# Two-layer modulated transformer with MLA, retention, gated linear attention and routed experts

A Trainium2 kernel in Tile, and a series of changes to it. Each change is traced through the code, then its result is given.

The kernel runs two layers over four 128-row token tiles, each layer mixing three branches (MLA, retention and gated linear attention), followed by a feed-forward block and routed experts. Weights arrive on the SyncE queue into `raw`, are split by ScalarE and VectorE into an F32R pair `wh` and `wl`, and are multiplied against activations that are split the same way. PSUM is shared out as three `mm`, two `tr` and three `sc` banks, and large SBUF tiles share the nine `s8` slots of the first phase. Work put off with `s.later` is traced after a given number of `s.step()` calls, and `mod_chain` is a generator that computes modulation columns a little at a time. Tile orders every read behind the writes traced before it, so the order in which the Python code traces instructions decides what a read sees.

## The inputs

The reference program's inputs, by name, type and shape:

~~~text
x: float32 [1, 256, 1024]
c: float32 [1, 1024]
ctx: float32 [1, 256, 1024]
c_ctx: float32 [1024]
mod_w: float32 [2, 1024, 6144]
mod_b: float32 [2, 6144]
norm1_w: float32 [2, 1024]
norm2_w: float32 [2, 1024]
w_in: float32 [2, 1024, 6592]
mla_q_norm: float32 [2, 256]
mla_w_uq: float32 [2, 256, 768]
mla_kv_norm: float32 [2, 128]
mla_w_ukv: float32 [2, 128, 1024]
ret_decay_logit: float32 [2, 2, 4]
ret_norm_w: float32 [2, 512]
gla_w_gate: float32 [2, 2, 16, 256]
gla_b_gate: float32 [2, 2, 256]
gla_norm_w: float32 [2, 512]
w_branch: float32 [2, 3, 512, 1024]
w_out: float32 [2, 1024, 1024]
ffn_w_gate: float32 [1, 1024, 2816]
ffn_w_up: float32 [1, 1024, 2816]
ffn_w_down: float32 [1, 2816, 1024]
moe_router: float32 [1, 1024, 8]
moe_w_gate: float32 [1, 8, 1024, 2816]
moe_w_up: float32 [1, 8, 1024, 2816]
moe_w_down: float32 [1, 8, 2816, 1024]
final_norm_w: float32 [1024]
~~~

## The kernel

This version passes the check below. Parts that the changes do not touch are left out, as marked.

~~~python
from contextlib import ExitStack
import numpy as np
import concourse.bass as bass
import concourse.tile as tile
from concourse import mybir
F32 = mybir.dt.float32
F32R = mybir.dt.float32r
I32 = mybir.dt.int32
AF = mybir.ActivationFunctionType
OP = mybir.AluOpType
AX = mybir.AxisListType.X
D = 1024
KT = D // 128
CTX = 256
NT = 4
EPS = 1e-6
GRID_W = 64
IN_TOTAL = 6592
C_CQ, C_RQ, C_RK, C_RV, C_RG, C_GQ, C_GK, C_GV, C_GR, C_GZ, C_BG = (
    0, 416, 672, 928, 1440, 1952, 2208, 2464, 2976, 3488, 3520)
FF = 2816
NFT = FF // 128
NE = 8
MLA_SCALE = 96.0 ** -0.5
S1 = ((3, 2, 2), 5, 9)
S2 = ((16, 1, 1), 6, 1)
PARTS = {"S": (32,), "L": (64,), "M": (64, 32), "H": (128,), "B": (128, 32)}
KINDS = "LMSBMLMS"
SLOTS = {k: sum(v) for k, v in PARTS.items()}
OVER = "H"
GROUPS = [(0, 8), (8, 8), (16, 6)]
UNITS = [(p, g) for ps in ((0,), (1,), (2, 3), (4,), (5,), (6,), (7,)) for g in range(3) for p in ps]
AHEAD = 2
MODS = 16
GLUE = 100000
PACE = 2.05, 1.7, 1.65
def _constants():
# ... lines 38 to 40 left out
    def put(name, a):
        a = np.asarray(a, f).reshape(128, -1)
        off[name] = (sum(c.shape[1] for c in cols), a.shape[1])
        cols.append(a)
    put("ident", np.eye(128))
    def angles(pos, half):
        inv = (f(10000.0) ** (-np.arange(half, dtype=f) / f(half))).astype(f)
        ang = pos.astype(f)[:, None] * inv[None, :]
        return np.cos(ang).astype(f), np.sin(ang).astype(f)
# ... lines 50 to 69 left out
    def rng(lo, hi):
        return ((s_ > lo) & (s_ <= hi)).astype(f)
# ... lines 72 to 74 left out
    def rng2(lo, hi):
        return ((s_ >= lo) & (s_ < hi)).astype(f)
# ... lines 77 to 89 left out
    rank = np.empty(7)
    rank[sorted(range(7), key=lambda j: -SLOTS[KINDS[j + 1]])] = np.arange(7)
    put("rankat", np.broadcast_to(rank, (128, 7)))
    put("cap", np.broadcast_to([SLOTS[c] for c in KINDS], (128, 8)))
    put("elt", np.broadcast_to((e[None, :] < e[:, None]).reshape(1, 64), (128, 64)))
    return np.ascontiguousarray(np.concatenate(cols, 1)), off
CST, COFF = _constants()
class Cols:
    def __init__(s, t, c0):
        s.t, s.c0 = t, c0
    def __getitem__(s, i):
        p, n, c = i
        return s.t[p, n, c.start - s.c0:(512 if c.stop is None else c.stop) - s.c0]
class Kern:
# ... lines 104 to 108 left out
        s.queue, s.last_mm = [], None
    def t(s, pool, shape, dt=F32, tag=None, bufs=None):
        s.n += 1
        kw = {} if bufs is None else {"bufs": bufs}
        return pool.tile(list(shape), dt, name=f"{tag}_{s.n}", tag=tag, **kw)
    def ps(s, tag):
        return s.t(s.pp, [128, 512], F32, tag, s.psb[tag])
    def cst(s, name, shape=None):
        return s.cm[name]
    def consts(s, pool, names):
        o0 = COFF[names[0]][0]
        o1 = sum(COFF[names[-1]])
        c = s.t(pool, [128, o1 - o0], F32, "c_" + names[0], 1)
        s.nc.gpsimd.dma_start(c, s.A["cst"][:, o0:o1])
        for n in names:
            o, w = COFF[n]
            s.cm[n] = c[:, o - o0:o - o0 + w]
    def region(s, name, **kw):
        return s.tc.tile_pool(name=f"{name}{s.n}", bufs=1, reuse_waits="tile", **kw)
    def load(s, out, in_):
        s.last = s.nc.sync.dma_start(out, in_).ins
    def copy(s, eng, out, in_):
        if eng == "a":
            s.nc.scalar.copy(out, in_)
        else:
            s.nc.vector.tensor_copy(out, in_)
    def split(s, hi, lo, src):
        h = s.nc.scalar.copy(hi, src)
        l = s.nc.vector.tensor_tensor(lo, src, hi.bitcast(F32), OP.subtract)
        return h.ins, l.ins
    def weight(s, src, scale=None, more=None):
        a, b0 = src.shape[1], src.shape[2]
        b = b0 + (0 if more is None else more.shape[2])
        hi = s.t(s.ring, [128, a, b], F32R, "wh", s.rb[1])
        lo = s.t(s.ring, [128, a, b], F32R, "wl", s.rb[2])
        st = -(-a // s.rp)
        for k in range(0, a, st):
            n = min(st, a - k)
            raw = s.t(s.ring, [128, n, b], F32, "raw", s.rb[0])
            s.load(raw[:, :, :b0], src[:, k:k + n])
            if more is not None:
                s.load(raw[:, :, b0:], more[:, k:k + n])
            if scale is None:
                s.split(hi[:, k:k + n], lo[:, k:k + n], raw)
            else:
                for j in range(n):
                    f = scale[:, k + j:k + j + 1]
                    s.nc.scalar.mul(hi[:, k + j], raw[:, j], f)
                    s.nc.vector.scalar_tensor_tensor(lo[:, k + j], raw[:, j], f, hi[:, k + j].bitcast(F32),
                                                     OP.mult, OP.subtract)
        return hi, lo
# ... lines 160 to 164 left out
    def mmw(s, ps, items, first, last, wleft):
# ... lines 166 to 172 left out
        for i, (l, r) in enumerate(ops):
            s.last_mm = m(ps, l, r, start=first and i == 0, stop=last and i == len(ops) - 1).ins
    def later(s, n, f):
        s.queue.append([n, f])
    def step(s):
        for e in s.queue:
            e[0] -= 1
        s.flush(0)
# ... lines 181 to 194 left out
    def rsqrt(s, out, v, n):
        s.nc.vector.tensor_scalar(v, v, EPS, None, OP.add)
        s.nc.gpsimd.tensor_tensor(out, v, s.mhalf[:, :n], OP.pow)
    def small(s, n, tag="sm"):
        return s.t(s.cp, [128, n], F32, f"{tag}{n}", 6)
    def start(s):
# ... lines 201 to 207 left out
        s.vcol = cp.tile([128, 72], F32, name="vcol")
# ... lines 209 to 212 left out
        s.cond = cp.tile([128, KT, 2], F32, name="cond")
# ... lines 214 to 217 left out
        s.mhalf = cp.tile([128, 8], F32, name="mhalf")
        nc.gpsimd.memset(s.mhalf, -0.5)
        s.one = cp.tile([128, 1], F32, name="one")
        nc.gpsimd.memset(s.one, 1.0)
        s.vectors(nc.scalar, ("norm1_w", "norm2_w"))
    def vectors(s, q, names):
# ... lines 224 to 226 left out
        for name in names:
            a = s.A[name]
            n = int(np.prod(a.shape)) // 128
            if len(a.shape) == 2:
                a = a.rearrange("l (r p) -> (l r) p", p=128)
            else:
# ... lines 233 to 236 left out
        n = s.nrow - r0
        ps = s.ps("tr")
        nc.tensor.transpose(ps[:, :n], rows[:n], s.ident[:n, :n])
        nc.vector.tensor_copy(s.vcol[:, r0:r0 + n], ps[:, :n])
    def head_norms(s):
        s.vectors(s.nc.gpsimd, ("mla_q_norm", "mla_kv_norm", "ret_norm_w", "gla_norm_w"))
        s.hn = s.cp.tile([128, 16], F32, name="hn")
        r0 = s.vrow["ret_norm_w"][0]
        s.nc.vector.tensor_scalar(s.hn, s.vcol[:, r0:r0 + 16], 0.5, None, OP.mult)
    def vc(s, name, l, per):
        r = s.vrow[name][0] + l * per
        return s.vcol[:, r:r + per]
    def mod_start(s):
        nc = s.nc
        rows = s.t(s.sb, [96, 128], F32, "t2", s.nt2)
        nc.scalar.dma_start(rows, s.A["mod_b"].rearrange("l (r p) -> (l r) p", p=128))
        ps = s.ps("tr")
        nc.tensor.transpose(ps[:, :96], rows, s.ident[:96, :96])
        s.bcol = s.cp.tile([128, 2, 48], F32, name="bcol")
        nc.vector.tensor_copy(s.bcol, ps[:, :96].rearrange("p (l r) -> p l r", l=2))
        s.modc = [s.cp.tile([128, 48, 2], F32, name=f"modc{l}") for l in range(2)]
        nc.gpsimd.memset(s.modc[1], 0.0)
        s.mdone, s.mchain, s.mrun = (0, 0), s.mod_chain(), True
    def mod_load(s, raw, l, c, n):
        s.load(raw, s.A["mod_w"][l].rearrange("(k p) c -> p k c", p=128)[:, :, c * 128:(c + n) * 128])
        return l, c, n, raw
    def mod_mm(s, l, c, n, raw):
        nc = s.nc
        ps = s.ps("mm")
        w = n * 128
        for k in range(KT):
            j = 32 * (k % 4)
            nc.tensor.matmul(ps[j:j + 32, :w], s.cond32[:, k, :], raw[:, k, :], start=(k < 4), stop=(k >= 4))
        part = s.t(s.sb, [128, 512], F32, "t2", s.nt2)
        nc.scalar.copy(part[:, :w], ps[:, :w])
        return l, c, n, part
    def mod_fin(s, l, c, n, part):
        nc = s.nc
        pt = s.ps("mm")
        for b in range(n):
            nc.tensor.matmul(pt[:, 2 * b:2 * b + 2], part[:, b * 128:(b + 1) * 128], s.cst("sel2"),
                             start=True, stop=True)
        nc.vector.tensor_tensor(s.modc[l][:, c:c + n, :], pt[:, :2 * n].rearrange("p (b s) -> p b s", b=n),
                                s.bcol[:, l, c:c + n].unsqueeze(2).to_broadcast([128, n, 2]), OP.add)
    def mod_chain(s):
        nc = s.nc
        def load(l, c, q):
            raw = s.t(s.sb, [128, 2, 512], F32, "mraw", 1)
            s.load(raw, s.A["mod_w"][l].rearrange("(k p) c -> p k c", p=128)[:, 2 * q:2 * q + 2, c * 128:c * 128 + 512])
            return raw
        def sums(acc, raw, q, m):
            for j in range(2):
                k = 2 * q + j
                for st in range(m):
                    f = s.cond[:, k, st:st + 1]
                    if k == 0:
                        nc.scalar.mul(acc[:, st], raw[:, j], f)
                    else:
                        nc.vector.scalar_tensor_tensor(acc[:, st], raw[:, j], f, acc[:, st], OP.mult, OP.add)
        def rows(acc, m):
            ps = s.ps("mm")
            w = m * 128
            for b in range(4):
                nc.tensor.matmul(ps[32 * b:32 * b + 32, :w], s.one.to_broadcast([128, 32]), acc[:, :, b * 128:(b + 1) * 128],
                                 start=True, stop=True)
            part = s.t(s.sb, [128, 512], F32, "t2", s.nt2)
            nc.scalar.copy(part[:, :w], ps[:, :w])
            return part
        def cols(l, c, part, m):
            pt = s.ps("mm")
            for st in range(m):
                nc.tensor.transpose(pt[:, st * 128:(st + 1) * 128], part[:, st * 128:(st + 1) * 128], s.ident)
            nc.vector.tensor_tensor(s.modc[l][:, c:c + 4, :m],
                                    pt[:, :m * 128].rearrange("p (s b r) -> p b s r", s=m, r=32)[:, :, :, 0],
                                    s.bcol[:, l, c:c + 4].unsqueeze(2).to_broadcast([128, 4, m]), OP.add)
            s.mdone = (l, c + 4)
        todo = [(l, c) for l in range(2) for c in range(0, 48, 4) if (l, c) >= (0, 16)]
        raw = load(*todo[0], 0)
        fin = None
        for i, (l, c) in enumerate(todo):
            m = 1 if (l, c) >= (1, 16) else 2
            yield
            acc = s.t(s.mp, [128, m, 512], F32, "macc", 1)
            for q in range(4):
                if q:
                    yield
                sums(acc, raw, q, m)
                if (l, c, q) != (1, 44, 3):
                    raw = load(l, c, q + 1) if q < 3 else load(*todo[i + 1], 0)
                if fin:
                    cols(*fin)
                    fin = None
            yield
            fin = l, c, rows(acc, m), m
            if (l, c + 4) in ((1, MODS), (1, 48)):
                yield
                cols(*fin)
                fin = None
                yield "end"
    def tick(s):
        s.nw += 1
        if s.every and s.nw // s.every > (s.nw - 1) // s.every:
            s.trickle()
    def trickle(s):
        if s.mrun and next(s.mchain, "end") == "end":
            s.mrun = False
    def mod_until(s, l, c):
        while s.mdone < (l, c):
            next(s.mchain)
    def mod_scale(s, l, part, w, out=None, k0=0, k1=KT):
        out = s.t(s.cp, [128, KT, 2], F32, "cola", 2) if out is None else out
        n = k1 - k0
        s.nc.vector.scalar_tensor_tensor(out[:, k0:k1], s.modc[l][:, part * 8 + k0:part * 8 + k1], 1.0,
                                         w[:, k0:k1].unsqueeze(2).to_broadcast([128, n, 2]), OP.add, OP.mult)
        return out
    def mod_shift(s, l, part):
        return s.modc[l][:, part * 8:part * 8 + 8]
    def mod_rows(s, l, part, k, f=1.0, pool=None):
        nc = s.nc
        g = s.t(pool or s.rg, [128, 1024], F32, f"grow{k}", 1)
# ... lines 357 to 371 left out
    def norms(s, a, b, n1, n0):
        xn = {}
        class N:
            u = None
            @staticmethod
            def tile(t, x):
                if t % 2 == 0:
                    xt = s.s8(F32, (128, 2, 1024))
                    xn[t], xn[t + 1] = xt[:, 0], xt[:, 1]
                s.norm_xn(x, xn[t])
                if t == 1:
                    N.u = s.u_tiles()
                for j, n in enumerate((n1 if t == 1 else n0) if t % 2 else ()):
                    s.later(n, lambda k=2 * j: s.u_part(N.u, xn, a, b, t < 2, k))
            @staticmethod
            def rest():
                for k in range(0, KT, 2):
                    s.u_part(N.u, xn, a, b, 0, k)
        return N
    def u_tiles(s):
        return s.t(s.sb, [128, KT, 512], F32R, "uh", 1), s.t(s.sb, [128, KT, 512], F32R, "ul", 1)
    def u_part(s, u, xn, a, b, st, k0):
        nc = s.nc
        t0 = 0 if st else 2
        c = slice(t0 * 128, t0 * 128 + 256)
        ps = s.ps("tr")
        uf = s.t(s.sb, [128, 512], F32, "t2", s.nt2)
        for j in range(2):
            k, o = k0 + j, j * 256
            for t in range(2):
                nc.tensor.transpose(ps[:, o + t * 128:o + (t + 1) * 128],
                                    xn[t0 + t][:, k * 128:(k + 1) * 128], s.ident)
            if j == 0:
                nc.scalar.activation(uf[:, o:o + 256], ps[:, o:o + 256], AF.Identity, bias=b[:, k, st:st + 1],
                                     scale=a[:, k, st:st + 1])
            else:
                nc.vector.tensor_scalar(uf[:, o:o + 256], ps[:, o:o + 256], a[:, k, st:st + 1],
                                        b[:, k, st:st + 1], OP.mult, OP.add)
        s.split(u[0][:, k0:k0 + 2, c], u[1][:, k0:k0 + 2, c], uf.rearrange("p (k c) -> p k c", k=2))
    def pairs(s, chunks, jobs):
        kk = sum(c[3] for c in chunks)
        for j in range(0, len(jobs), 2):
            two = [(s.ps("mm"),) + job for job in jobs[j:j + 2]]
            i = 0
            for c in chunks:
                for ps, out, items, wleft, evac in two:
                    s.mmw(out(ps), items(c), i == 0, i + c[3] == kk, wleft)
                    if i + c[3] == kk:
                        evac(ps)
                        s.tick()
                    s.step()
                i += c[3]
    def nat(s, chunks, n, act, tiles, evac):
        jobs = []
        for t in tiles:
            a, b = n(t) if callable(n) else (0, n)
            def items(c, t=t, a=a, b=b):
                hi, lo, k0, nk = c
                sl = slice(t * 128, (t + 1) * 128)
                return [((act[0][:, k0 + k, sl], act[1][:, k0 + k, sl]), (hi[:, k, a:b], lo[:, k, a:b]))
                        for k in range(nk)]
            jobs.append((lambda ps, a=a, b=b: ps[:, a:b], items, False, lambda ps, t=t: evac(t, ps)))
        s.pairs(chunks, jobs)
    def cols(s, chunks, act, c0, evac):
        jobs = []
        for m in range(4):
            a = c0(m) if callable(c0) else c0
            def items(c, m=m, a=a):
                hi, lo, k0, nk = c
                sl = slice(m * 128, (m + 1) * 128)
                return [((hi[:, k, sl], lo[:, k, sl]), (act[0][:, k0 + k, a:512], act[1][:, k0 + k, a:512]))
                        for k in range(nk)]
            jobs.append((lambda ps, a=a: ps[:, a:], items, True, lambda ps, m=m: evac(m, ps)))
        s.pairs(chunks, jobs)
    def tra(s, chunks, m0, M, act, c0, c1, ps=None):
        ps = s.ps("mm") if ps is None else ps
        kk = sum(c[3] for c in chunks)
        i = 0
        for hi, lo, k0, nk in chunks:
            s.mmw(ps[:M, c0:c1], [((hi[:, k, m0:m0 + M], lo[:, k, m0:m0 + M]),
                                   (act[0][:, k0 + k, c0:c1], act[1][:, k0 + k, c0:c1])) for k in range(nk)],
                  i == 0, i + nk == kk, True)
            i += nk
        s.tick()
        return ps
    def wcols(s, w, c0, n, scale=None, more=None):
        K = w.shape[0] // 128
        v = w.rearrange("(k p) c -> p k c", p=128)
        step = min(K, max(1, 2048 // n))
        out = []
        for k0 in range(0, K, step):
            nk = min(step, K - k0)
            hi, lo = s.weight(v[:, k0:k0 + nk, c0:c0 + n], None if scale is None else scale[:, k0:k0 + nk],
                              more=more and v[:, k0:k0 + nk, more[0]:sum(more)])
            out.append((hi, lo, k0, nk))
        return out
    def rope(s, x, nh, w, half, cos, sin):
        nc = s.nc
        g = w // (2 * half)
        a = s.t(s.sb, [128, 512], F32, "t2", s.nt2)[:, :nh * w].rearrange("p (h w) -> p h w", h=nh)
        b = s.t(s.sb, [128, 512], F32, "t2", s.nt2)[:, :nh * w].rearrange("p (h w) -> p h w", h=nh)
        d = cos.shape[1]
        m = nh * w // d
        cb = cos.unsqueeze(1).to_broadcast([128, m, d])
        xm, am = (x, a) if m == nh else (v.rearrange("p h (g d) -> p (h g) d", d=d) for v in (x, a))
        nc.vector.tensor_tensor(am, xm, cb, OP.mult)
        for q in range(g):
            for y in range(2):
                o = slice(q * 2 * half + y * half, q * 2 * half + (y + 1) * half)
                i = slice(q * 2 * half + (1 - y) * half, q * 2 * half + (2 - y) * half)
                nc.vector.tensor_tensor(b[:, :, o], x[:, :, i],
                                        sin[:, o].unsqueeze(1).to_broadcast([128, nh, half]), OP.mult)
        nc.vector.tensor_tensor(x, a, b, OP.add)
    def s8(s, dt=F32, shape=(128, 4, 512)):
        return s.t(s.sb, shape, dt, "s8", s.ns8)
    def two(s, c0, dt=F32):
        if c0:
            b = s.s8(dt, (128, 2, 4, 512 - c0))
            return [Cols(b[:, i], c0) for i in range(2)]
        return [Cols(s.s8(dt), 0) for i in range(2)]
    def mla_in(s, l, u, TQ):
        nc, A = s.nc, s.A
        s.cqh = s.s8(F32R, (128, 3, 512))
        s.cql = s.s8(F32R, (128, 3, 512))
        s.kr, s.gz = [None] * NT, [None] * NT
        fold = MLA_SCALE
        def evac(t, ps):
            qq = t in TQ
            v, r = s.small(2), s.small(2)
            j = s.t(s.sb, [128, 512], F32, "t2", s.nt2)
            if qq:
                nc.scalar.activation(j[:, :256], ps[:, 0:256], AF.Square, scale=1.0 / 16.0, accum_out=v[:, 0:1])
            nc.scalar.activation(j[:, 256:384], ps[:, 256:384], AF.Square, scale=128.0 ** -0.5,
                                 accum_out=v[:, 1:2])
            lo = 0 if qq else 1
            s.rsqrt(r[:, lo:2], v[:, lo:2], 2 - lo)
            cn = s.t(s.sb, [128, 512], F32, "t2", s.nt2)
            if qq:
                nc.vector.tensor_scalar(cn[:, 0:256], ps[:, 0:256], r[:, 0:1], None, OP.mult)
            nc.vector.tensor_scalar(cn[:, 256:384], ps[:, 256:384], r[:, 1:2], None, OP.mult)
            both = s.t(s.sb, [128, 2, 32], F32, "kr", NT)
            kr, s.gz[t] = both[:, 0:1], both[:, 1]
            s.kr[t] = kr
            nc.scalar.copy(both.rearrange("p a b -> p (a b)"), ps[:, 384:448])
            if t >= 2:
                s.rope(kr, 1, 32, 8, s.cst("mcos")[:, (t - 2) * 32:(t - 1) * 32],
                       s.cst("msin")[:, (t - 2) * 32:(t - 1) * 32])
            def rest():
                pt = s.ps("tr")
                b0 = 0 if qq else 2
                for b in range(b0, 3):
                    nc.tensor.transpose(pt[:, b * 128:(b + 1) * 128], cn[:, b * 128:(b + 1) * 128], s.ident)
                sl = slice(t * 128, (t + 1) * 128)
                s.split(s.cqh[:, b0:3, sl], s.cql[:, b0:3, sl],
                        pt[:, b0 * 128:384].rearrange("p (b q) -> p b q", q=128))
            s.later(2, rest)
        ch = s.wcols(A["w_in"][l], 0, 416, more=(C_GZ, 32))
        s.nat(ch, 448, u, range(NT), evac)
    def mla_up(s, l, TQ):
        nc, A = s.nc, s.A
        wq = s.wcols(A["mla_w_uq"][l], 0, 768, s.vc("mla_q_norm", l, 2))
        wk = s.wcols(A["mla_w_ukv"][l], 0, 1024, s.vc("mla_kv_norm", l, 1))
        qT = [s.s8(F32, (96, 4, 512)) for _ in range(2)]
        kT = [s.s8(F32, (96, 4, 512)) for _ in range(2)]
        vv = s.s8()
        def turn(n, dst, sl):
            for g in range(2):
                pt = s.ps("tr")
                for h in range(4):
                    nc.tensor.transpose(pt[:96, h * 128:(h + 1) * 128], n[:, g * 4 + h, :], s.ident)
                s.copy("v" if g else "a", dst[g][:, :, sl], pt[:96].rearrange("p (h q) -> p h q", h=4))
        for t in range(NT):
            if t == 2:
                s.flush()
            sl = slice(t * 128, (t + 1) * 128)
            if t in TQ:
                qn = s.t(s.rg, [128, 8, 96], F32, "qn", 2)
                for h0, nh in ((0, 5), (5, 3)):
                    ps = s.ps("mm")
                    n = nh * 96
                    i = 0
                    for hi, lo, k0, nk in wq:
                        for k in range(nk):
                            s.mm3(ps[:, :n], (s.cqh[:, k0 + k, sl], s.cql[:, k0 + k, sl]),
                                  (hi[:, k, h0 * 96:h0 * 96 + n], lo[:, k, h0 * 96:h0 * 96 + n]), i == 0, i == 1)
                            i += 1
                    s.step()
                    s.copy("a", qn[:, h0:h0 + nh], ps[:, :n].rearrange("p (h d) -> p h d", d=96))
                if t >= 2:
                    s.rope(qn[:, :, 64:96], 8, 32, 8, s.cst("mcos")[:, (t - 2) * 32:(t - 1) * 32],
                           s.cst("msin")[:, (t - 2) * 32:(t - 1) * 32])
                s.later(2, lambda qn=qn, sl=sl: turn(qn, qT, sl))
            kn = s.t(s.rg, [128, 8, 96], F32, "qn", 2)
            hi, lo = wk[0][0], wk[0][1]
            hv = hi[:, 0].rearrange("p (h d) -> p h d", d=128)
            lv = lo[:, 0].rearrange("p (h d) -> p h d", d=128)
            cs = (s.cqh[:, 2, sl], s.cql[:, 2, sl])
            ps = s.ps("mm")
            s.mm3(ps, cs, (hv[:, :, 0:64], lv[:, :, 0:64]), True, True)
            s.step()
            s.copy("v", kn[:, :, 0:64], ps.rearrange("p (h d) -> p h d", d=64))
            nc.gpsimd.tensor_copy(kn[:, :, 64:96], s.kr[t].to_broadcast([128, 8, 32]))
            ps = s.ps("mm")
            s.mm3(ps, cs, (hv[:, :, 64:128], lv[:, :, 64:128]), True, True)
            s.step()
            s.copy("a", vv[:, t], ps)
            s.later(2, lambda kn=kn, sl=sl: turn(kn, kT, sl))
        s.flush()
        return qT, kT, vv
# ... lines 581 to 618 left out
    def silu_gate(s, l, c, o, u, TQ):
        nc = s.nc
        def evac(t, ps):
            th = s.t(s.sb, [128, 512], F32, "th", 4)
            nc.scalar.activation(th, ps, AF.Tanh, scale=0.5)
            nc.vector.scalar_tensor_tensor(th, th, 1.0, ps, OP.add, OP.mult)
            nc.vector.tensor_tensor(o[:, t], o[:, t], th, OP.mult)
        s.nat(s.wcols(s.A["w_in"][l], c, 512), 512, u, TQ, evac)
    def ret_in(s, l, u, TQ):
        nc, A = s.nc, s.A
        qkT = s.s8()
        def evac(t, ps):
            lo = 0 if t in TQ else 256
            x = s.t(s.sb, [128, 512], F32, "t2", s.nt2)
            s.copy("a", x[:, lo:], ps[:, lo:])
            if t >= 2:
                s.rope(x.rearrange("p (h d) -> p h d", d=64), 8, 64, 32,
                       s.cst("rcos")[:, (t - 2) * 32:(t - 1) * 32], s.cst("rsin")[:, (t - 2) * 64:(t - 1) * 64])
            def rest():
                pt = s.ps("tr")
                b0 = lo // 128
                for b in range(b0, 4):
                    nc.tensor.transpose(pt[:, b * 128:(b + 1) * 128], x[:, b * 128:(b + 1) * 128], s.ident)
                s.copy("v", qkT[:, b0:, t * 128:(t + 1) * 128], pt[:, lo:].rearrange("p (b q) -> p b q", q=128))
            s.later(3, rest)
        s.nat(s.wcols(A["w_in"][l], C_RQ, 512), lambda t: (0 if t in TQ else 256, 512), u, range(NT), evac)
        return qkT
    def ret_decay(s):
# ... lines 647 to 654 left out
        s.lg = s.cp.tile([128, 16], F32, name="rlg")
        nc.vector.scalar_tensor_tensor(s.lg, x, 0.0, e, OP.min, OP.subtract)
        s.lgn = s.cp.tile([128, 16], F32, name="rlgn")
        nc.vector.tensor_scalar(s.lgn, s.lg, -1.0, None, OP.mult)
        s.lg256 = s.cp.tile([128, 16], F32, name="rl256")
        nc.vector.tensor_scalar(s.lg256, s.lg, 256.0, None, OP.mult)
    def ret_D(s, l, h, ctx):
# ... lines 662 to 664 left out
        D = s.t(s.rg, [128, 512], F32, "D", 3)
# ... lines 666 to 677 left out
    def ret_core(s, l, qkT, rv, out, need_ctx):
# ... lines 679 to 681 left out
        for h in range(4):
# ... lines 683 to 697 left out
            O = s.ps("sc")
# ... lines 699 to 712 left out
            for t in range(T0, NT):
                sl = slice(t * 128, (t + 1) * 128)
                nc.vector.tensor_scalar(out[:, t, h * 128:(h + 1) * 128], O[:, sl], mv[:, t, 0:1], r[:, t:t + 1],
                                        OP.subtract, OP.mult)
    def yT(s, y, tiles):
        nc = s.nc
        yh, yl = s.two(tiles[0] * 128, F32R)
        def turn(t):
# ... lines 721 to 724 left out
            s.split(yh[:, :, sl], yl[:, :, sl], pt.rearrange("p (b q) -> p b q", q=128))
        for i, t in enumerate(tiles):
            s.later(2 + i, lambda t=t: turn(t))
        return yh, yl
    def gla_gate(s, l):
        nc, A = s.nc, s.A
        gzw = s.s8(F32, (33, 2, 512))
        gz, wg = gzw[:, 0], gzw[:, 1]
        nc.gpsimd.memset(gz[32:33], 1.0)
# ... lines 734 to 736 left out
        nc.gpsimd.dma_start(wg[32:33, :], A["gla_b_gate"][l].rearrange("d c -> (d c)").unsqueeze(0))
        pt = s.ps("tr")
        for t in range(NT):
            nc.tensor.transpose(pt[:32, t * 128:(t + 1) * 128], s.gz[t], s.ident)
        s.copy("a", gz[0:32], pt[0:32])
        return gzw
    def gla_in(s, l, u, TQ, gzw):
        nc, A = s.nc, s.A
        gz, wg = gzw[:, 0], gzw[:, 1]
        c0 = TQ[0] * 128
        la, e = s.s8(), s.s8()
        for t in range(NT):
            ps = s.ps("mm")
            nc.tensor.matmul(ps, gz[:, t * 128:(t + 1) * 128], wg, start=True, stop=True)
            nc.scalar.activation(e[:, t], ps, AF.Abs)
            nc.vector.tensor_scalar(la[:, t], ps, 0.0, None, OP.min)
        nc.scalar.activation(e, e, AF.Exp, scale=-1.0)
        nc.scalar.activation(e, e, AF.Ln, bias=1.0)
        nc.vector.tensor_tensor(la, la, e, OP.subtract)
        gqk = s.s8()
        def evac(m, ps):
            if m < 2:
                nc.scalar.mul(gqk[:, m, c0:], ps[:, c0:], 0.125)
            else:
                s.copy("a", gqk[:, m], ps)
        s.cols(s.wcols(A["w_in"][l], C_GQ, 512), u, lambda m: c0 if m < 2 else 0, evac)
        gv = s.s8()
        s.nat(s.wcols(A["w_in"][l], C_GV, 512), 512, u, range(NT), lambda t, ps: s.copy("a", gv[:, t], ps))
        return la, gqk, gv
    def gla_states(s):
        S = []
# ... lines 768 to 776 left out
    def gla_core(s, la, gqk, gv, out, need_ctx):
        nc = s.nc
        S = s.gla_states()
        order = {0: [0, 1, 2, 3], 1: [1, 0, 3, 2]}
        ver = [0, 0]
        seen = [0, 0]
        pre = {}
        def prep(t, d, q_on):
            r = []
            buf = s.s8(F32, (128, 2, 5, 128))
            for p in range(2):
                pa = s.ps("sc")
                w = 512 if q_on else 256
                nc.tensor.matmul(pa[:, :w], la[:, t, d * 256 + p * 128:d * 256 + (p + 1) * 128],
                                 s.cst(f"gm{d}")[:, :w], start=True, stop=True)
                ex = s.t(s.rg, [128, 5, 128], F32, "gex", 2)
                nc.scalar.activation(ex[:, :w // 128].rearrange("p a b -> p (a b)"), pa[:, :w], AF.Exp)
                sl = slice(t * 128, (t + 1) * 128)
                q, k = gqk[:, p, sl], gqk[:, 2 + p, sl]
                dec = s.t(s.sb, [128, 1], F32, "gdec", 8)
                e = 127 if d == 0 else 0
                nc.vector.tensor_copy(dec, ex[:, 0, e:e + 1])
                kk = buf[:, p, 0:2]
                qq = off = None
                if q_on:
                    nc.scalar.activation(ex[:, 4], pa[:, 256:384], AF.Exp, scale=-1.0)
                    qq = buf[:, p, 2:4]
                    nc.vector.tensor_tensor(qq, q.unsqueeze(1).to_broadcast([128, 2, 128]), ex[:, 0:3:2], OP.mult)
                    nc.vector.tensor_tensor(kk, k.unsqueeze(1).to_broadcast([128, 2, 128]), ex[:, 1:5:3], OP.mult)
                    off = buf[:, p, 4]
                    a, b = (slice(64, 128), slice(0, 64)) if d == 0 else (slice(0, 64), slice(64, 128))
                    nc.vector.tensor_tensor(off[:, a], q[:, a], ex[:, 3, a], OP.mult)
                    nc.vector.tensor_tensor(off[:, b], k[:, b], ex[:, 3, b], OP.mult)
                else:
                    nc.vector.tensor_tensor(kk[:, 0], k, ex[:, 1], OP.mult)
                r.append((qq, kk, off, dec))
            pre[t, d] = r
        def update(t, d):
            r = pre[t, d]
            pt = s.ps("tr")
            for p in range(2):
                nc.tensor.transpose(pt[:, p * 128:(p + 1) * 128], r[p][1][:, 0], s.ident)
            kn = s.t(s.rg, [128, 256], F32, "gkn", 2)
            s.copy("a", kn, pt[:, :256])
            pd = s.ps("sc")
            for p in range(2):
                nc.tensor.matmul(pd[:, p * 256:(p + 1) * 256], kn[:, p * 128:(p + 1) * 128],
# ... lines 824 to 836 left out
        def state(d):
            return None if seen[d] == 0 else [S[d][p][seen[d] % 2] for p in range(2)]
        def output(t, sts):
# ... lines 840 to 864 left out
            O = s.ps("sc")
# ... lines 866 to 908 left out
    def gates(s, l, i, half, u, c0):
        ths = []
        def evac(m, ps):
            th = s.t(s.sb, [128, 512], F32, "th", 4)
            s.nc.scalar.activation(th[:, c0:], ps[:, c0:], AF.Tanh, scale=0.5)
            ths.append(th)
        s.cols(s.wcols(s.A["w_in"][l], C_BG + i * 1024 + half * 512, 512), u, c0, evac)
        return ths
    def branch(s, l, i, half, y, u, z, c0, scale, ths):
        nc, A = s.nc, s.A
        def evac(m, ps):
            th = ths[m]
            zz = z[half][:, m, c0:]
            if i == 0:
                nc.vector.scalar_tensor_tensor(zz, th[:, c0:], 1.0, ps[:, c0:], OP.add, OP.mult)
            else:
                nc.vector.scalar_tensor_tensor(th[:, c0:], th[:, c0:], 1.0, ps[:, c0:], OP.add, OP.mult)
                nc.vector.tensor_tensor(zz, zz, th[:, c0:], OP.add)
# ... lines 927 to 936 left out
    def gated_add(s, x, ps, g, eng=None):
        tmp = s.t(s.sb, [128, 512], F32, "t2", s.nt2)
        s.nc.vector.tensor_tensor(tmp, ps, g, OP.mult)
        (eng or s.nc.vector).tensor_tensor(x, x, tmp, OP.add)
    def out_proj(s, l, z, x, g, tiles, then=None):
        A = s.A
        zh, zl = z
        for half in range(2):
            w = s.wcols(A["w_out"][l], half * 512, 512)
            jobs = []
            for t in tiles:
                def items(c, t=t):
                    hi, lo, k0, nk = c
                    sl = slice(t * 128, (t + 1) * 128)
                    return [((zh[k0 // 4][:, k, sl], zl[k0 // 4][:, k, sl]), (hi[:, k], lo[:, k])) for k in range(nk)]
                def evac(ps, t=t):
                    s.gated_add(x[t][:, half * 512:(half + 1) * 512], ps,
                                g[0 if t >= 2 else 1][:, half * 512:(half + 1) * 512])
                    if half and then:
                        then(t, x[t])
                jobs.append((lambda ps: ps, items, False, evac))
            s.pairs(w, jobs)
    def ffn(s, v, x, gate, between, then):
# ... lines 960 to 962 left out
        for f0, nf in [(0, 2)] + [(f, 4) for f in range(2, NFT, 4)]:
            hh, hl = s.s8(F32R), s.s8(F32R)
            for m in range(nf):
                if m % 2 == 0:
                    G = s.wcols(wg, (f0 + m) * 128, 256)
                    U = s.wcols(wu, (f0 + m) * 128, 256)
# ... lines 969 to 981 left out
            W = [s.weight(dv[:, f0:f0 + nf, half * 512:(half + 1) * 512]) for half in range(2)]
# ... lines 983 to 998 left out
    def router(s):
        nc = s.nc
        s.bl = s.cp.tile([128, NE], F32, name="bl")
# ... lines 1002 to 1026 left out
    def route(s, x):
        nc, A = s.nc, s.A
        def norm(i):
            nc.scalar.mul(s.xs[i], x[2 + i], s.rr[i])
# ... lines 1031 to 1034 left out
        L = s.t(s.rg, [128, 2, NE], F32, "lg", 1)
# ... lines 1036 to 1074 left out
    def order(s):
        nc = s.nc
        V, N = s.V, NE - 1
        with s.tc.issue_after(s.last_oh):
            nc.vector.tensor_copy(V[:, 4], s.pc[:, 0:8])
        W = s.W = s.t(s.hp, [128, 6, NE], F32, "W", 1)
# ... lines 1081 to 1099 left out
    def background(s):
        if s.bg and next(s.bg[0], "end") == "end":
            s.bg.pop(0)
    def finish(s):
        while s.bg:
            s.background()
    def onehots(s, part, n, first, pos, gate):
# ... lines 1107 to 1110 left out
        OHT = part["oht"] = s.t(s.rg, [128, 256], F32, f"oht{n}", {32: 4, 64: 2, 128: 1}[n])
        part["gs"] = s.t(s.rg, [128, 1], F32, f"gs{n}", 4)
        OH = part["oh"] = [s.t(s.rg, [128, 128], F32, "oh", 4) for i in range(2)]
# ... lines 1114 to 1163 left out
        def down(wd, f0, nf):
            for f in range(f0, f0 + nf, 2):
                yield wd[:, f:f + 2]
# ... lines 1167 to 1191 left out
    def gate_up(s, st, f0, nf):
        return (s.full_gate_up if st["parts"][0]["n"] == 128 else s.few_gate_up)(st, f0, nf)
# ... lines 1194 to 1357 left out
    def last_norm(s):
        fw = s.t(s.ring, [128, 2, 1024], F32, "raw", s.rb[0])[:, 0]
        s.nc.scalar.dma_start(fw, s.A["final_norm_w"].unsqueeze(0).to_broadcast([128, 1024]))
        return fw
# ... lines 1362 to 1382 left out
    def layer(s, l, u, TQ):
        c0 = TQ[0] * 128
        need_ctx = l == 0
        with s.region("mla") as s.rg:
            s.consts(s.rg, ["mcos", "msin"])
            s.mla_in(l, u, TQ)
            q, k, v = s.mla_up(l, TQ)
            y = s.mla_attn(q, k, v, need_ctx)
        def half(i, h, g=None):
            s.branch(l, i, h, y, u, z, c0, (None, s.hn[:, l * 4:l * 4 + 4], s.hn[:, 8 + l * 4:8 + l * 4 + 4])[i],
                     g or s.gates(l, i, h, u, c0))
        g = s.gates(l, 0, 0, u, c0)
        rv = s.s8()
        s.nat(s.wcols(s.A["w_in"][l], C_RV, 512), 512, u, range(NT), lambda t, ps: s.copy("a", rv[:, t], ps))
        qkT = s.ret_in(l, u, TQ)
        z = s.two(c0)
        half(0, 0, g)
        half(0, 1)
# ... lines 1401 to 1403 left out
        with s.region("ret") as s.rg:
            s.consts(s.rg, ["dist"])
            o = s.s8()
            with s.tc.high_priority(offset=-70):
                s.ret_core(l, qkT, rv, o, need_ctx)
        s.silu_gate(l, C_RG, o, u, TQ)
        la, gqk, gv = s.gla_in(l, u, TQ, gzw)
        y = s.yT(o, TQ)
        g = s.gates(l, 1, 0, u, c0)
        half(1, 0, g)
        if need_ctx:
            half(1, 1)
        with s.region("gla") as s.rg:
            s.consts(s.rg, ["gm0", "gm1", "mfb"])
            o = s.s8()
            with s.tc.high_priority(offset=100):
                s.gla_core(la, gqk, gv, o, need_ctx)
        if not need_ctx:
            half(1, 1)
        s.silu_gate(l, C_GR, o, u, TQ)
        y = s.yT(o, TQ)
        g = s.gates(l, 2, 0, u, c0)
        half(2, 0, g)
        half(2, 1)
        return s.zsplit(z, c0)
    def run(s):
        tc, nc, A = s.tc, s.nc, s.A
        es = ExitStack()
        s.cp = es.enter_context(tc.tile_pool(name="const", bufs=1))
        s.es = es
        with es, ExitStack() as s.pes:
            s.banks(mm=3, tr=2, sc=3)
            s.phase1()
            s.phase2()
    def banks(s, **n):
        s.pes.close()
        s.psb = n
        s.pp = s.pes.enter_context(s.tc.tile_pool(name=f"ps{s.n}", bufs=1, space=bass.MemoryType.PSUM,
                                                  reuse_waits="tile"))
    def pools(s, name, rb, nt2, ns8):
        es = ExitStack()
        def pool(n):
            return es.enter_context(s.tc.tile_pool(name=n + name, bufs=1, reuse_waits="tile"))
        if name == "1":
            s.sb, s.ring = pool("sb"), pool("ring")
        else:
            s.ring, s.sb = pool("ring"), pool("sb")
        s.rb, s.nt2, s.ns8, s.rp = rb, nt2, ns8, 2 if name == "1" else 1
        return es
    def phase1(s):
        nc, A = s.nc, s.A
        with s.pools("1", *S1):
            x = s.load_x()
            s.start()
            s.mod_start()
            xn = s.norm_all(x, range(NT))
            u = s.u_tiles()
            sh, w = s.mod_shift(0, 0), s.vc("norm1_w", 0, 8)
            a = s.t(s.cp, [128, KT, 2], F32, "cola", 2)
            pend = []
            for c in range(0, KT + 4, 2):
                if c < KT:
                    new = [s.mod_mm(*s.mod_load(s.s8(F32, (128, KT, 256)), 0, p + c, 2)) for p in (0, 8)]
                if 2 <= c <= KT:
                    for x in pend:
                        s.mod_fin(*x)
                    s.mod_scale(0, 1, w, out=a, k0=c - 2, k1=c)
                pend = new
                if c >= 4:
                    for st in (1, 0):
                        s.u_part(u, xn, a, sh, st, c - 4)
            s.head_norms()
            s.rw = s.cp.tile([128, KT, NE], F32, name="rw")
            nc.gpsimd.dma_start(s.rw, A["moe_router"][0].rearrange("(k p) e -> p k e", p=128))
            s.every = PACE[0]
            with s.region("mod") as s.mp:
                with s.tc.issue_after(s.last):
                    s.consts(s.cp, ["rcos", "rsin"])
                    z = s.layer(0, u, list(range(NT)))
                s.xp = s.es.enter_context(s.tc.tile_pool(name="xres", bufs=1, side="right", reuse_waits="tile"))
                with s.region("ffn") as s.rg:
# ... lines 1485 to 1489 left out
                    s.mod_until(0, 40)
                    a = s.mod_scale(0, 4, s.vc("norm2_w", 0, 8))
                    n = s.norms(a, s.mod_shift(0, 3), (2, 3, 4, 5), ())
                    s.out_proj(0, z, x, g, list(range(NT)), n.tile)
                    def gate():
                        s.mod_until(0, 48)
                        return [s.mod_rows(0, 5, k) for k in range(2)]
                    def then(t, xt):
                        if t == 0:
                            s.mod_until(1, MODS)
                            a = s.mod_scale(1, 1, s.vc("norm1_w", 1, 8))
                            s.nn = s.norms(a, s.mod_shift(1, 0), (2, 2, 3, 3), (2, 2, 3, 3))
                        s.nn.tile(t, xt)
                    s.ffn(n.u, x, gate, n.rest, then)
                    u = s.nn.u
            with s.region("mod") as s.mp:
# ... lines 1506 to 1508 left out
                s.hq = s.es.enter_context(s.tc.tile_pool(name="route", bufs=1, side="right", reuse_waits="tile"))
# ... lines 1510 to 1526 left out
    def load_ctx(s, x):
        xt = s.s8(F32, (128, 2, 1024))
        s.load(xt, s.A["ctx"][0].rearrange("(t p) c -> p t c", p=128))
        x[0], x[1] = xt[:, 0], xt[:, 1]
    def load_x(s, pool=None):
        x = {}
        s.load_ctx(x)
# ... lines 1534 to 1536 left out
        return x
    def norm_all(s, x, tiles):
        xn = {}
        for t in tiles:
# ... lines 1541 to 1545 left out
    def moe(s, x):
# ... lines 1547 to 1555 left out
            def start(p):
                sts[p] = {}
                W, c = (s.V, NE - 1) if p == 0 else (s.W, p)
                s.bg.append(s.dispatch(sts[p], W[:, 2:4, c:c + 1], W[:, 0:2, c:c + 1], KINDS[p]))
# ... lines 1560 to 1586 left out
        W = s.W
# ... lines 1588 to 1597 left out
        def value(i, hi, why):
            return nc.values_load(ci[0:1, i, 0:1], min_val=0, max_val=hi, skip_runtime_bounds_check_because=why)
# ... lines 1600 to 1625 left out
_INS = ['x', 'c', 'ctx', 'c_ctx', 'mod_w', 'mod_b', 'norm1_w', 'norm2_w', 'w_in', 'mla_q_norm', 'mla_w_uq',
# ... lines 1627 to 1629 left out
def kernel(**inputs):
# ... lines 1631 to 1634 left out
    for name in _INS + ["cst"]:
# ... lines 1636 to 1639 left out
        A[name] = nc.dram_tensor(f"in_{name}_dram", a.shape, mybir.dt.from_np(a.dtype), kind="ExternalInput").ap()
    out = nc.dram_tensor("out_0_dram", (1, 256, 1024), F32, kind="ExternalOutput").ap()
# ... lines 1642 to 1646 left out
~~~

## The check

Each version is built for the chip and then run in the instruction-level simulator with its race detector on. The run must end, and the outputs must be finite and agree with the reference within bounds. A version can fail by a data race (a PSUM bank conflict among them), a semaphore race, a deadlock, NaN or inf, wrong values, a read of memory that it has not written, or a refusal by the build. The simulator fills memory that was never written with NaN and refuses most reads of bytes that still belong to an earlier tile. Tile gives a tile its slot at its first write; tiles of one tag take their slots in the order in which the code first writes them, while other ready work may be reordered; a deadlock over slots is found when the kernel is built.

## Change 1, to the kernel above

~~~diff
--- before.py
+++ after.py
@@ -257,16 +257,20 @@
         s.modc = [s.cp.tile([128, 48, 2], F32, name=f"modc{l}") for l in range(2)]
         nc.gpsimd.memset(s.modc[1], 0.0)
         s.mdone, s.mchain, s.mrun = (0, 0), s.mod_chain(), True
-    def mod_load(s, raw, l, c, n):
-        s.load(raw, s.A["mod_w"][l].rearrange("(k p) c -> p k c", p=128)[:, :, c * 128:(c + n) * 128])
-        return l, c, n, raw
-    def mod_mm(s, l, c, n, raw):
-        nc = s.nc
-        ps = s.ps("mm")
+    def mod_load(s, l, c, n):
+        src = s.A["mod_w"][l].rearrange("(k p) c -> p k c", p=128)[:, :, c * 128:(c + n) * 128]
+        raws = []
+        for k in (0, 4):
+            raws.append(s.s8(F32, (128, 4, n * 128)))
+            s.load(raws[-1], src[:, k:k + 4])
+        return l, c, n, raws
+    def mod_mm(s, l, c, n, raws, tag):
+        nc = s.nc
+        ps = s.ps(tag)
         w = n * 128
         for k in range(KT):
             j = 32 * (k % 4)
-            nc.tensor.matmul(ps[j:j + 32, :w], s.cond32[:, k, :], raw[:, k, :], start=(k < 4), stop=(k >= 4))
+            nc.tensor.matmul(ps[j:j + 32, :w], s.cond32[:, k, :], raws[k // 4][:, k % 4, :], start=(k < 4), stop=(k >= 4))
         part = s.t(s.sb, [128, 512], F32, "t2", s.nt2)
         nc.scalar.copy(part[:, :w], ps[:, :w])
         return l, c, n, part
@@ -408,10 +412,10 @@
                 nc.vector.tensor_scalar(uf[:, o:o + 256], ps[:, o:o + 256], a[:, k, st:st + 1],
                                         b[:, k, st:st + 1], OP.mult, OP.add)
         s.split(u[0][:, k0:k0 + 2, c], u[1][:, k0:k0 + 2, c], uf.rearrange("p (k c) -> p k c", k=2))
-    def pairs(s, chunks, jobs):
+    def pairs(s, chunks, jobs, at=2, tags=("mm", "mm")):
         kk = sum(c[3] for c in chunks)
-        for j in range(0, len(jobs), 2):
-            two = [(s.ps("mm"),) + job for job in jobs[j:j + 2]]
+        for j in range(0, len(jobs), at):
+            two = [(s.ps(tag),) + job for tag, job in zip(tags, jobs[j:j + at])]
             i = 0
             for c in chunks:
                 for ps, out, items, wleft, evac in two:
@@ -421,7 +425,7 @@
                         s.tick()
                     s.step()
                 i += c[3]
-    def nat(s, chunks, n, act, tiles, evac):
+    def nat(s, chunks, n, act, tiles, evac, **kw):
         jobs = []
         for t in tiles:
             a, b = n(t) if callable(n) else (0, n)
@@ -431,7 +435,7 @@
                 return [((act[0][:, k0 + k, sl], act[1][:, k0 + k, sl]), (hi[:, k, a:b], lo[:, k, a:b]))
                         for k in range(nk)]
             jobs.append((lambda ps, a=a, b=b: ps[:, a:b], items, False, lambda ps, t=t: evac(t, ps)))
-        s.pairs(chunks, jobs)
+        s.pairs(chunks, jobs, **kw)
     def cols(s, chunks, act, c0, evac):
         jobs = []
         for m in range(4):
@@ -454,7 +458,7 @@
             i += nk
         s.tick()
         return ps
-    def wcols(s, w, c0, n, scale=None, more=None):
+    def wcols(s, w, c0, n, scale=None, more=None, between=None):
         K = w.shape[0] // 128
         v = w.rearrange("(k p) c -> p k c", p=128)
         step = min(K, max(1, 2048 // n))
@@ -464,6 +468,8 @@
             hi, lo = s.weight(v[:, k0:k0 + nk, c0:c0 + n], None if scale is None else scale[:, k0:k0 + nk],
                               more=more and v[:, k0:k0 + nk, more[0]:sum(more)])
             out.append((hi, lo, k0, nk))
+            if between and not k0:
+                between()
         return out
     def rope(s, x, nh, w, half, cos, sin):
         nc = s.nc
@@ -525,8 +531,15 @@
                 s.split(s.cqh[:, b0:3, sl], s.cql[:, b0:3, sl],
                         pt[:, b0 * 128:384].rearrange("p (b q) -> p b q", q=128))
             s.later(2, rest)
-        ch = s.wcols(A["w_in"][l], 0, 416, more=(C_GZ, 32))
-        s.nat(ch, 448, u, range(NT), evac)
+        kw = {}
+        if l == 0:
+            rest = []
+            ch = s.wcols(A["w_in"][l], 0, 416, more=(C_GZ, 32), between=lambda: rest.extend(s.between[0]()))
+            s.later(NT, lambda: s.between[1](rest))
+            kw = dict(at=4, tags=("mm", "mm", "sc", "sc"))
+        else:
+            ch = s.wcols(A["w_in"][l], 0, 416, more=(C_GZ, 32))
+        s.nat(ch, 448, u, range(NT), evac, **kw)
     def mla_up(s, l, TQ):
         nc, A = s.nc, s.A
         wq = s.wcols(A["mla_w_uq"][l], 0, 768, s.vc("mla_q_norm", l, 2))
@@ -1460,18 +1473,15 @@
             u = s.u_tiles()
             sh, w = s.mod_shift(0, 0), s.vc("norm1_w", 0, 8)
             a = s.t(s.cp, [128, KT, 2], F32, "cola", 2)
-            pend = []
-            for c in range(0, KT + 4, 2):
-                if c < KT:
-                    new = [s.mod_mm(*s.mod_load(s.s8(F32, (128, KT, 256)), 0, p + c, 2)) for p in (0, 8)]
-                if 2 <= c <= KT:
-                    for x in pend:
-                        s.mod_fin(*x)
-                    s.mod_scale(0, 1, w, out=a, k0=c - 2, k1=c)
-                pend = new
-                if c >= 4:
+            def half(k, loads):
+                for x in [s.mod_mm(*x, tag) for x, tag in zip(loads, ("mm", "sc"))]:
+                    s.mod_fin(*x)
+                s.mod_scale(0, 1, w, out=a, k0=k, k1=k + 4)
+                for k in (k, k + 2):
                     for st in (1, 0):
-                        s.u_part(u, xn, a, sh, st, c - 4)
+                        s.u_part(u, xn, a, sh, st, k)
+            half(0, [s.mod_load(0, p, 4) for p in (0, 8)])
+            s.between = [lambda: [s.mod_load(0, p + 4, 4) for p in (0, 8)], lambda x: half(4, x)]
             s.head_norms()
             s.rw = s.cp.tile([128, KT, NE], F32, name="rw")
             nc.gpsimd.dma_start(s.rw, A["moe_router"][0].rearrange("(k p) e -> p k e", p=128))
~~~

The change computes the opening modulation in two halves from four-chunk loads and runs the second half inside layer 0's `mla_in`, whose four jobs now share `mm` and `sc` banks. Two things are to be checked: whether `half(4, x)` writes `u` chunks 4 to 7 before the first `mmw` that reads them, and whether the `mm`, `sc` and `s8` slots it needs can come free while those jobs are open.

For `w_in`, K is 8 and `step = min(K, max(1, 2048 // n))` with n = 416 gives 4, so `wcols` returns two chunks, k0 = 0 and k0 = 4, and calls `between` once, which puts two load tuples into `rest`. With `at=4` and four jobs, `pairs` traces four `mmw` and four `s.step()` calls on the first chunk, which reads `u` chunks 0 to 3. The entry from `s.later(NT, ...)` counts down from 4 and comes due at the fourth step. `half(4, x)` is thus traced before the first `mmw` on k0 = 4, and its writes come first.

At that point the jobs hold two of three `mm` and two of three `sc` banks. The `mod_mm` tiles take the third of each, `nc.scalar.copy` into `part` empties them, and both `mod_fin` tiles pass through the third `mm` slot in turn. `u_part` uses `tr` and `t2`, which the open jobs do not hold. The four `s8` loads can reuse the four of `half(0, ...)`, read only by earlier matmuls; `cqh` and `cql` are first written later. Nothing waits on the open jobs.

Verdict: it passes the check.

Result: the version passed the check.

## Change 2, on top of change 1

~~~diff
--- before.py
+++ after.py
@@ -276,7 +276,7 @@
         return l, c, n, part
     def mod_fin(s, l, c, n, part):
         nc = s.nc
-        pt = s.ps("mm")
+        pt = s.ps("tr")
         for b in range(n):
             nc.tensor.matmul(pt[:, 2 * b:2 * b + 2], part[:, b * 128:(b + 1) * 128], s.cst("sel2"),
                              start=True, stop=True)
@@ -435,7 +435,7 @@
                 return [((act[0][:, k0 + k, sl], act[1][:, k0 + k, sl]), (hi[:, k, a:b], lo[:, k, a:b]))
                         for k in range(nk)]
             jobs.append((lambda ps, a=a, b=b: ps[:, a:b], items, False, lambda ps, t=t: evac(t, ps)))
-        s.pairs(chunks, jobs, **kw)
+        s.pairs(chunks, jobs)
     def cols(s, chunks, act, c0, evac):
         jobs = []
         for m in range(4):
~~~

The change moves the PSUM tile of `mod_fin` from `mm` to `tr` and has `nat` call `pairs` without the keyword arguments it receives. Two things are to be checked: whether the two `tr` slots serve `mod_fin` and `u_part` in code order, and whether the step count given to `s.later(NT, ...)` puts the writes of `u` chunks 4 to 7 ahead of every `mmw` that reads them.

In `half`, each `mod_fin` writes its `pt`, and the VectorE add into `s.modc[l]` empties it. The `u_part` tiles come after both, and their readers need `a` and `b`, which those earlier adds supply. No `tr` tile's last reader waits on a later `tr` tile, so two slots serve them in code order.

`mla_in` still builds `kw = dict(at=4, ...)`, but `s.pairs(chunks, jobs)` drops it, so `at` is 2. The chunks are k0 = 0 and k0 = 4, since 2048 // 416 is 4. The first two jobs are traced as t = 0 on k0 = 0, step 1; t = 1 on k0 = 0, step 2; t = 0 on k0 = 4, step 3; t = 1 on k0 = 4, step 4.

The entry from `s.later(NT, ...)` needs four steps, so `half(4, x)` is traced after both `mmw` calls on k0 = 4. Those read chunks 4 to 7 of `uh` and `ul`, while `half(0, ...)` wrote only chunks 0 to 3. No earlier write exists to order them behind, so the t = 0 product reads unwritten `uh`; a chip would multiply leftover bytes.

Verdict: it reads memory that it has not written, or goes out of bounds.

Result: the version read memory that it had not written, or went out of bounds.

~~~text
RuntimeError: Attempt to read data for sbuf tensor uh_22_133 (id: 31) accessed memory that's uninitialized
~~~

## Change 3, to the kernel above

~~~diff
--- before.py
+++ after.py
@@ -115,10 +115,10 @@
         return s.t(s.pp, [128, 512], F32, tag, s.psb[tag])
     def cst(s, name, shape=None):
         return s.cm[name]
-    def consts(s, pool, names):
+    def consts(s, pool, names, dt=F32):
         o0 = COFF[names[0]][0]
         o1 = sum(COFF[names[-1]])
-        c = s.t(pool, [128, o1 - o0], F32, "c_" + names[0], 1)
+        c = s.t(pool, [128, o1 - o0], dt, "c_" + names[0], 1)
         s.nc.gpsimd.dma_start(c, s.A["cst"][:, o0:o1])
         for n in names:
             o, w = COFF[n]
@@ -753,6 +753,9 @@
         nc.scalar.activation(e, e, AF.Exp, scale=-1.0)
         nc.scalar.activation(e, e, AF.Ln, bias=1.0)
         nc.vector.tensor_tensor(la, la, e, OP.subtract)
+        la2 = s.s8(F32R), s.s8(F32R)
+        s.split(*la2, la)
+        la = la2
         gqk = s.s8()
         def evac(m, ps):
             if m < 2:
@@ -787,8 +790,9 @@
             for p in range(2):
                 pa = s.ps("sc")
                 w = 512 if q_on else 256
-                nc.tensor.matmul(pa[:, :w], la[:, t, d * 256 + p * 128:d * 256 + (p + 1) * 128],
-                                 s.cst(f"gm{d}")[:, :w], start=True, stop=True)
+                for i, x in enumerate(la):
+                    nc.tensor.matmul(pa[:, :w], x[:, t, d * 256 + p * 128:d * 256 + (p + 1) * 128],
+                                     s.cst(f"gm{d}")[:, :w], start=(i == 0), stop=(i == 1))
                 ex = s.t(s.rg, [128, 5, 128], F32, "gex", 2)
                 nc.scalar.activation(ex[:, :w // 128].rearrange("p a b -> p (a b)"), pa[:, :w], AF.Exp)
                 sl = slice(t * 128, (t + 1) * 128)
@@ -1414,7 +1418,8 @@
         if need_ctx:
             half(1, 1)
         with s.region("gla") as s.rg:
-            s.consts(s.rg, ["gm0", "gm1", "mfb"])
+            s.consts(s.rg, ["gm0", "gm1"], F32R)
+            s.consts(s.rg, ["mfb"])
             o = s.s8()
             with s.tc.high_priority(offset=100):
                 s.gla_core(la, gqk, gv, o, need_ctx)
~~~

The change splits `la` into two F32R `s8` tiles in `gla_in`, loads `gm0` and `gm1` as F32R, and accumulates two matmuls in `prep`. Two things are to be checked: whether the `ns8` slots cover every `s8` tile live from the split to the last `prep`, and whether the two F32R products into `pa` sum to the former F32 result within the bounds.

`S1` gives `ns8` = 9. Once `o` has been written, seven `s8` tiles stay occupied: the two of `z`, used again by `half(2, ...)` and `zsplit`; the two of the split `la` and `gqk`, read by every remaining `prep`; `gv`, passed to `gla_core`; and `o`, read afterwards by `silu_gate`. Two slots remain for `buf`, where the single `la` tile left three.

`order` takes direction 0 through tiles 2, 3 and direction 1 through tiles 3, 2. With the two directions taken in step, `prep(2, 0)` and `prep(3, 1)` take the last two slots. `output(t, sts)` takes a tile and no direction, while `pre` is filled per `(t, d)`, so it joins both directions of one tile, and the `buf` of (2, 0) is held until (2, 1) exists, and that of (3, 1) until (3, 0) exists. Whichever comes third, its first write into `buf`, the VectorE product into `qq`, waits for a slot that only an output behind it can release. That output waits for this very product, and the circle is closed.

The numerics are never reached: `hi` plus `lo` would carry `la` into one accumulating group, but the build finds the deadlock first.

Verdict: it deadlocks.

Result: the version deadlocked.

~~~text
DeadlockException: Deadlock detected!
Tile s8_771_3727 (needed by I-3736, InstTensorTensor from kernel.py::808) is waiting for a slot of tag 's8' of pool 'sb1' (bufs=9); all of that tag's slots are held by s8_452_1883, s8_453_1884, s8_579_2623, s8_580_2624, s8_581_2627, s8_599_2770, s8_684_3408, s8_751_3653, s8_761_3690.
Tile sc_788_3795 (needed by I-3796, InstMatmult from kernel.py::794) is waiting for a slot of tag 'sc' of pool 'ps0' (bufs=3); all of that tag's slots are held by sc_779_3753, sc_780_3754, sc_783_3777.
Tile th_842_4158 (needed by I-4159, InstActivation from kernel.py::917) is waiting for a slot of tag 'th' of pool 'sb1' (bufs=4); all of that tag's slots are held by th_818_3984, th_819_4000, th_834_4077, th_836_4098.
[cut]
~~~

## Change 4, on top of change 1

~~~diff
--- before.py
+++ after.py
@@ -276,7 +276,7 @@
         return l, c, n, part
     def mod_fin(s, l, c, n, part):
         nc = s.nc
-        pt = s.ps("mm")
+        pt = s.ps("tr")
         for b in range(n):
             nc.tensor.matmul(pt[:, 2 * b:2 * b + 2], part[:, b * 128:(b + 1) * 128], s.cst("sel2"),
                              start=True, stop=True)
~~~

The change takes the PSUM tile `pt` of `mod_fin` from the tag `tr` instead of `mm`. Two things are to be checked: whether each `tr` tile's last reader depends on no later `tr` tile, given two slots shared by `mod_fin`, `u_part` and `rest`, and whether the add into `s.modc[l]` still precedes the `mod_scale` and `u_part` reads of those columns.

`half` traces two `mod_fin` calls and then four `u_part` calls, and each takes one `tr` tile. The reader of `pt` is the VectorE add, whose other input `s.bcol` was copied out of a `tr` tile back in `mod_start`. The readers of a `u_part` tile are the ScalarE activation and the VectorE `tensor_scalar`; they need `a` and `b`, which come from the two earlier adds. The `rest` closures of `evac` are traced from the second chunk on, after `half(4, x)`, and `split` reads their tile directly. Every last reader depends only on earlier `tr` tiles, so two slots turn over in code order.

`mod_fin` writes columns 0 to 3 and 8 to 11 of `s.modc[0]` in the first half, and 4 to 7 and 12 to 15 in the second. `mod_scale` then reads columns `8 + k` to `8 + k + 3`, and `u_part` takes its bias from columns k to k + 3. Both are traced after the adds, and Tile orders the reads behind them. In `pt`, each `start=True` matmul has its own two columns; the Trainium skill's PSUM page says such a flag clears bits and not data, so earlier columns survive.

Verdict: it passes the check.

Result: the version passed the check.
